# A change to a kernel

A Trainium2 kernel in Tile. Each change is traced through the code before it is run; then its result is given, and at the end why.

## The inputs

From the reference program:

~~~python
D_MODEL = 1024
BATCH = 1
SEQ = 2048
DEPTH = 1
GRID_W = 64
HEAD_DIM = 64
ATTN_WIDTH = D_MODEL // 2
N_HEADS = ATTN_WIDTH // HEAD_DIM
N_KV_HEADS = max(1, N_HEADS // 4)
KV_WIDTH = N_KV_HEADS * HEAD_DIM
CONV_CH = D_MODEL - ATTN_WIDTH
CONV_GROUPS = 8
CONV_GROUP_DIM = CONV_CH // CONV_GROUPS
MIX_WIDTH = ATTN_WIDTH + CONV_CH
IN_COLS = ATTN_WIDTH + 2 * KV_WIDTH + 2 * CONV_CH
CONV_WIDTH = 31
FFN_CONV_WIDTH = 3
D_FF = (11 * D_MODEL // 4 + 127) // 128 * 128
ROPE_THETA = 10000.0
ROPE_FREQS = HEAD_DIM // 4
Q_BLOCK = 128
EPS = 1e-6
ALPHA = (2.0 * DEPTH) ** 0.25
BETA = (8.0 * DEPTH) ** -0.25
kernel_name = "hybrid_attn_conformer_convffn_deepnorm_adaln"
_first_inputs = setup_inputs
_narrow_inputs = setup_inputs
~~~

The reference program's inputs, by name, type and shape:

~~~text
x: float32 [1, 2048, 1024]
c: float32 [1, 1024]
w_ada: float32 [1, 1024, 6144]
b_ada: float32 [1, 6144]
w_in: float32 [1, 1024, 1792]
q_norm_g: float32 [1, 64]
k_norm_g: float32 [1, 64]
conv_dw_w: float32 [1, 31, 512]
conv_dw_b: float32 [1, 512]
conv_ln_g: float32 [1, 512]
conv_ln_b: float32 [1, 512]
w_conv_pw2: float32 [1, 512, 512]
attn_out_g: float32 [1, 8, 64]
conv_out_g: float32 [1, 8, 64]
w_o: float32 [1, 1024, 1024]
ln1_g: float32 [1, 1024]
ln1_b: float32 [1, 1024]
w_up: float32 [1, 1024, 5632]
ffn_dw_w: float32 [1, 3, 5632]
ffn_dw_b: float32 [1, 5632]
w_down: float32 [1, 2816, 1024]
ln2_g: float32 [1, 1024]
ln2_b: float32 [1, 1024]
~~~

## The kernel

This version passes the check below. Parts that the changes do not touch are left out, as marked.

~~~python
from contextlib import ExitStack
import numpy as np
import concourse.bass as bass
import concourse.tile as tile
from concourse import mybir
from concourse._compat import with_exitstack
from concourse.masks import make_identity
F32 = mybir.dt.float32
F32R = mybir.dt.float32r
AF = mybir.ActivationFunctionType
ALU = mybir.AluOpType
AX = mybir.AxisListType.X
PSUM = bass.MemoryType.PSUM
DRAM = bass.MemoryType.DRAM
P = 128
D = 1024
S = 2048
NT = 16
KD = D // P
NH = 8
HD = 64
DFF = 2816
NJ = DFF // P
CW = 31
EPS = 1e-6
ALPHA = 2.0 ** 0.25
@with_exitstack
def layer_kernel(ctx, tc, x, cT, w_ada, b_ada, w_in, qg2, kg2, rope, conv_t, cmask, mmask,
                 conv_b, conv_ln_g, conv_ln_b, w_pw2, attn_g, conv_g, w_o, ln1, w_up,
                 dw_w, dw_b, w_down, ln2, out, upto=99, dbg=None):
    nc = tc.nc
    V, A, G, T, SY = nc.vector, nc.scalar, nc.gpsimd, nc.tensor, nc.sync
    dbg = dbg or {}
    x_v = x.rearrange("(h b r s) d -> h r s b d", h=2, b=64, r=8)
    out_v = out.rearrange("(h b r s) d -> h r s b d", h=2, b=64, r=8)
    def pool(es, name, side="left", space=None):
        kw = dict(space=space) if space is not None else dict(side=side)
        return es.enter_context(tc.tile_pool(name=name, bufs=1, reuse_waits="tile", **kw))
    const = pool(ctx, "const")
    dram = ctx.enter_context(tc.tile_pool(name="dram", bufs=1, space=DRAM))
    q_d = dram.tile([NT, P, 512], F32, name="q_d")
    h_d = dram.tile([NT, P, 512], F32, name="h_d")
    mix_d = dram.tile([KD, P, S], F32, name="mix_d")
    mod_d = dram.tile([4, D], F32, name="mod_d")
    x1_d = dram.tile([NT, P, D], F32, name="x1_d")
    u_d = dram.tile([2, 2, 2, P, 4, 512], F32, name="u_d")
    t_d = dram.tile([2, 4, P, 4, 512], F32, name="t_d")
    g_d = dram.tile([NJ, P, S], F32, name="g_d")
    ident = const.tile([P, P], F32, name="ident")
    make_identity(nc, ident)
    ones = const.tile([P, P], F32, name="ones")
    V.memset(ones, 1.0)
    blk = const.tile([P, 2], F32, name="blk")
# ... lines 54 to 56 left out
    mhalf = const.tile([P, 32], F32, name="mhalf")
    V.memset(mhalf, -0.5)
    agc = const.tile([P, 4], F32, name="agc")
    cgc = const.tile([P, 4], F32, name="cgc")
    clg = const.tile([P, 4], F32, name="clg")
    clb = const.tile([P, 4], F32, name="clb")
    gf = const.tile([P, 2 * NJ], F32, name="gf")
    psx = ExitStack()
    psp = pool(psx, "psp", space=PSUM)
    def bank():
        return psp.tile([P, 512], F32, name="b", bufs=8)
    def load_rows(t, s):
        for i in range(2):
            SY.dma_start(t[i * 64:(i + 1) * 64], x_v[s // 8, s % 8, i])
    def rstd_of(pl, var, n, tag):
        t = pl.tile([P, n], F32, name=tag + "_e", bufs=3)
        V.tensor_scalar(t, var, EPS, None, op0=ALU.add)
        r = pl.tile([P, n], F32, name=tag + "_r", bufs=3)
        G.tensor_tensor(r, t, mhalf[:, 0:n], op=ALU.pow)
        return r
    def ln_stats(pl, src, tag):
        n = src.shape[-1] // 512
        st = pl.tile([P, n, 6], F32, name=tag + "_st", bufs=3)
        for i in range(n):
            V.bn_stats(st[:, i, :], src[:, i * 512:(i + 1) * 512])
        mv = pl.tile([P, 2], F32, name=tag + "_mv", bufs=3)
        V.bn_aggr(mv, st)
        return mv[:, 0:1], rstd_of(pl, mv[:, 1:2], 1, tag)
    def affine(dst, src, mu, r, g, b):
        V.scalar_tensor_tensor(dst, src, mu, g, op0=ALU.subtract, op1=ALU.mult)
        V.scalar_tensor_tensor(dst, dst, r, b, op0=ALU.mult, op1=ALU.add)
    def affine3(pl, dst, src, mu, r, g, b, tag):
        nm = pl.tile([P, 1], F32, name=tag + "_n", bufs=3)
        G.tensor_scalar(nm, mu, r, -1.0, op0=ALU.mult, op1=ALU.mult)
        A.activation(dst, src, AF.Identity, scale=r, bias=nm)
        G.tensor_tensor(dst, dst, g, op=ALU.mult)
        V.tensor_tensor(dst, dst, b, op=ALU.add)
    def mm3(ps, wh, wl, mh, ml, first, last):
        T.matmul(ps, lhsT=wh, rhs=mh, start=first, stop=False)
        T.matmul(ps, lhsT=wh, rhs=ml, start=False, stop=False)
        T.matmul(ps, lhsT=wl, rhs=mh, start=False, stop=last)
    def split(hi, lo, src, eh=None, el=None):
        if eh is None:
            A.activation(hi, src, AF.Copy)
        else:
            eh.tensor_scalar(hi, src, 1.0, 0.0, op0=ALU.mult, op1=ALU.add)
        (el or V).tensor_tensor(lo, src, hi.bitcast(F32), op=ALU.subtract)
    def transpose4(src, w=P):
        ps = bank()
        for i in range(4):
            T.transpose(ps[:, i * P:(i + 1) * P], src(i), ident)
        return ps
    kv = ExitStack()
    kvp = pool(kv, "kvp")
    K1 = kvp.tile([P, 2, S], F32R, name="K1")
    vt = kvp.tile([P, NT, P], F32, name="vt")
    units = [(p, c) for c in range(4) for p in range(4)]
    prep0 = []
    mmk = kvp.tile([P, 2, 4], F32, name="mmk")
    SY.dma_start(mmk[64:72], mmask)
    def drain(gen, n=None):
        while n is None or n > 0:
            if next(gen, "end") == "end":
                return
            n = None if n is None else n - 1
    def unit_prep(pl, p, c, res):
        g = p // 2
        mm = pl.tile([P, 8, 4], F32, name="mm", bufs=2)
        mz = pl.tile([P, 72], F32, name="mz", bufs=2)
        V.memset(mz, 0.0)
        qd = []
        for h in range(2):
            t = pl.tile([P, 4, 2, 64], F32, name="qd", bufs=3)
# ... lines 130 to 134 left out
        for h in range(2):
            ps = transpose4(lambda i: qd[h][:, i].rearrange("p a d -> p (a d)"))
            q1 = pl.tile([P, 512], F32R, name="q1%d" % h, bufs=2)
            q2 = pl.tile([P, 512], F32R, name="q2%d" % h, bufs=2)
# ... lines 139 to 161 left out
    with ExitStack() as ph:
# ... lines 163 to 168 left out
        chunks = {"kv": (512, 256), "q": (0, 512), "g": (1280, 512), "a": (768, 512)}
        def alloc_w(pl, *names):
            for n in names:
                wih[n] = pl.tile([P, KD, chunks[n][1]], F32R, name="wh_" + n)
                wil[n] = pl.tile([P, KD, chunks[n][1]], F32R, name="wl_" + n)
        alloc_w(wi, "kv", "q")
        alloc_w(wi2, "g", "a")
        qgt = wks.tile([P, 2, 64], F32, name="qgt")
        kgt = wks.tile([P, 2, 64], F32, name="kgt")
        cs = wks.tile([P, KD], F32, name="cs")
        row_h = wks.tile([P, D], F32, name="row_h")
        row_s = wks.tile([P, D], F32, name="row_s")
        ste = ExitStack()
        st = pool(ste, "st")
        def t4k(shape=(P, D), stage=False):
            if stage:
                return st.tile(list(shape), F32, name="stage", bufs=10)
            return wks.tile(list(shape), F32, name="x", bufs=3)
        c_sb = wks.tile([P, KD], F32, name="c_sb")
        SY.dma_start(c_sb, cT)
        A.activation(cs, c_sb, AF.Silu)
        def load_x(s):
            xt = t4k()
            load_rows(xt, s)
            return xt
        def load_w(n, stage=False):
            c0, w = chunks[n]
            kk = D // w
            for k in range(0, KD, kk):
                raw = t4k((P, kk, w), stage)
                SY.dma_start(raw, w_in[k * P:(k + kk) * P, c0:c0 + w].rearrange("(k p) c -> p k c", p=P))
                split(wih[n][:, k:k + kk, :], wil[n][:, k:k + kk, :], raw)
        def ada_row(v):
            r = t4k(stage=True)
            SY.dma_start(r[0:1, :], b_ada[0:1, v * D:(v + 1) * D])
            return r
        csb = st.tile([P, KD, P], F32, name="csb")
# ... lines 206 to 208 left out
        acc = row_s
# ... lines 210 to 222 left out
        b1 = ada_row(1)
# ... lines 224 to 234 left out
        def ada_later():
            for i, v in enumerate((2, 3, 4, 5)):
                for h in range(2):
                    c0 = v * D + h * 512
                    acc = wk.tile([P, 512], F32, name="acc", bufs=1)
                    for k in range(KD):
                        raw = wk.tile([P, 512], F32, name="ar", bufs=3)
# ... lines 242 to 247 left out
                    br = wk.tile([P, 512], F32, name="ar", bufs=3)
# ... lines 249 to 261 left out
        def prep(s, xt=None):
            xt = xt if xt is not None else load_x(s)
            mu, r = ln_stats(wk, xt, "ln0")
            affine(xt, xt, mu, r, row_s, row_h)
            uh = wk.tile([P, KD, P], F32R, name="uh", bufs=3)
            ul = wk.tile([P, KD, P], F32R, name="ul", bufs=3)
            for hf in range(2):
                ps = transpose4(lambda i: xt[:, (hf * 4 + i) * P:(hf * 4 + i + 1) * P])
                pv = ps.rearrange("p (k t) -> p k t", t=P)
                split(uh[:, hf * 4:(hf + 1) * 4, :], ul[:, hf * 4:(hf + 1) * 4, :], pv)
            return uh, ul
        def proj(u, n):
            w = chunks[n][1]
            ps = bank()
            for k in range(KD):
                mm3(ps[:, 0:w], u[0][:, k, :], u[1][:, k, :], wih[n][:, k, :], wil[n][:, k, :],
                    k == 0, k == KD - 1)
            return ps
        def rms_rope(ps, n, gt, dst, tag):
            pv = ps.rearrange("p (h d) -> p h d", d=64)
            sq = wk.tile([P, n, 64], F32, name=tag + "a", tag="qa", bufs=1)
            A.activation(sq, pv, AF.Square)
            ss = wk.tile([P, n], F32, name=tag + "ss", bufs=2)
            V.tensor_reduce(ss, sq, axis=AX, op=ALU.add)
            V.tensor_scalar(ss, ss, 1.0 / 64, EPS, op0=ALU.mult, op1=ALU.add)
            r = wk.tile([P, n], F32, name=tag + "rst", bufs=2)
            G.tensor_tensor(r, ss, mhalf[:, 0:n], op=ALU.pow)
            qn = wk.tile([P, n, 64], F32, name=tag + "n", tag="qn", bufs=1)
            V.tensor_tensor(qn, pv, r.unsqueeze(2).broadcast_to([P, n, 64]), op=ALU.mult)
            t1 = wk.tile([P, n, 64], F32, name=tag + "b", tag="qa", bufs=1)
# ... lines 292 to 299 left out
        def keys(s, u):
            rt = wk.tile([P, 2, 64], F32, name="rt", bufs=2)
            SY.dma_start(rt, rope[:, s, :, :])
            gq = wk.tile([P, 2, 64], F32, name="gq", bufs=4)
            gk = wk.tile([P, 2, 64], F32, name="gk", bufs=2)
            G.tensor_tensor(gq, rt, qgt, op=ALU.mult)
            G.tensor_tensor(gk, rt, kgt, op=ALU.mult)
            ps = proj(u, "kv")
            A.activation(vt[:, s, :], ps[:, 128:256], AF.Copy)
            kr = wk.tile([P, 2, 64], F32, name="kr", bufs=2)
            rms_rope(ps[:, 0:128], 2, gk, kr, "k")
            return gq, kr
        def keys_end(s, kr):
            kp = bank()[:, 0:2 * P].rearrange("p (g t) -> p g t", g=2)
            for g in range(2):
                kd = wk.tile([P, 2, 64], F32, name="kd", bufs=2)
                G.tensor_scalar(kd, kr[:, g:g + 1, :].broadcast_to([P, 2, 64]), 1.0, 0.0,
                                op0=ALU.mult, op1=ALU.add)
                T.transpose(kp[:, g, :], kd.rearrange("p a d -> p (a d)"), ident)
            dst = K1[:, :, s * P:(s + 1) * P]
            A.activation(dst, kp, AF.Copy)
            V.tensor_tensor(dst[64:128], kp[64:128], dst[64:128].bitcast(F32), op=ALU.subtract)
        def queries(s, u, gq):
            ps = proj(u, "q")
            qr = wk.tile([P, 8, 64], F32, name="qr", tag="qr", bufs=3)
            rms_rope(ps, 8, gq, qr, "q")
            SY.dma_start(q_d[s], qr.rearrange("p h d -> p (h d)"))
        def glu(s, u):
            pg = proj(u, "g")
            yield
            sg = wk.tile([P, 512], F32, name="sg", tag="qr", bufs=3)
            A.activation(sg, pg, AF.Sigmoid)
            pa = proj(u, "a")
            V.tensor_tensor(sg, pa, sg, op=ALU.mult)
            SY.dma_start(h_d[s], sg)
            yield
# ... lines 336 to 338 left out
        wk = pool(ph, "wkA")
# ... lines 340 to 344 left out
        bg = ada_later()
# ... lines 346 to 389 left out
    ph = ExitStack()
    at = pool(ph, "at")
    wk = pool(ph, "wkB")
    K2 = at.tile([P, 2, S], F32R, name="K2")
# ... lines 394 to 397 left out
    def rescale(pl, o, gain, r):
        rb = pl.tile([P, 4, 2, 64], F32, name="rb", bufs=1)
        A.activation(rb, r.rearrange("p (i h) -> p i h", h=2).unsqueeze(3).broadcast_to([P, 4, 2, 64]), AF.Copy)
        ps = transpose4(lambda i: rb[:, i].rearrange("p h d -> p (h d)"))
        V.scalar_tensor_tensor(o, o, gain, ps, op0=ALU.mult, op1=ALU.mult)
    def unit_end(p, c, po, lp, ld):
        o = wk.tile([P, 512], F32, name="o", bufs=2)
        A.activation(o, po, AF.Copy)
        V.tensor_tensor(lp, lp, ld, op=ALU.add)
        osq = wk.tile([P, 512], F32, name="osq", bufs=1)
        A.activation(osq, o, AF.Square)
        ls = wk.tile([P, 8], F32, name="ls", bufs=2)
        yield
        yield
        pl = bank()
        for i in range(2):
            T.matmul(pl[i * 64:(i + 1) * 64, :], lhsT=ones[:, 0:64], rhs=lp[:, i, :], start=True, stop=True)
        l2 = wk.tile([P, 512], F32, name="l2", bufs=1)
        A.activation(l2, pl, AF.Square, scale=EPS ** 0.5)
        V.tensor_tensor(osq, osq, l2, op=ALU.add)
        yield
        yield
        st = bank()
# ... lines 421 to 424 left out
        for _ in range(5):
# ... lines 426 to 429 left out
    def unit_main(p, c, q, step, pvs):
# ... lines 431 to 433 left out
        lp = wk.tile([P, 2, 512], F32, name="lp", bufs=1)
        ld = wk.tile([P, 2, 512], F32, name="ld", bufs=1)
        first = {}
        for kt in range(NT):
            k1 = K1[:, g, kt * P:(kt + 1) * P]
            k2 = K2[0:72, g, kt * P:(kt + 1) * P]
            pr = wk.tile([P, 2, 512], F32, name="pr", bufs=5)
# ... lines 441 to 448 left out
            def pv(kt=kt, pr=pr):
                for i in range(2):
                    T.matmul(po[i * 64:(i + 1) * 64, :], lhsT=vt[:, kt, g * 64:(g + 1) * 64],
                             rhs=pr[:, i, :], start=kt == 0, stop=kt == NT - 1)
                if kt == NT - 1:
                    ends.append(unit_end(p, c, po, lp, ld))
# ... lines 455 to 466 left out
    rows = {}
    wrx = ExitStack()
    mixes = {}
    def load_wo():
        wr = pool(wrx, "wr", "right")
        wp = pool(wox, "wpC", "right")
        g1 = wp.tile([P, D], F32, name="row_g1")
        SY.dma_start(g1, mod_d[0:1].broadcast_to([P, D]))
        for k in range(KD):
            raw = wp.tile([P, D], F32, name="rw", bufs=1)
            SY.dma_start(raw, w_o[k * P:(k + 1) * P, :])
            woh.append(wp.tile([P, D], F32R, name="woh%d" % k))
            wol.append(wp.tile([P, D], F32R, name="wol%d" % k))
# ... lines 480 to 485 left out
        def load_mix(t):
            raw = wp.tile([P, KD, P], F32, name="mr", bufs=1)
            SY.dma_start(raw, mix_d[:, :, t * P:(t + 1) * P].rearrange("k p t -> p k t"))
            mh = wp.tile([P, KD, P], F32R, name="mh", bufs=2)
            ml = wp.tile([P, KD, P], F32R, name="ml", bufs=2)
            split(mh, ml, raw, None, G)
            mixes[t] = mh, ml
        mixes["load"] = load_mix
        mixes["raw"] = [wr.tile([P, KD, P], F32, name="wr%d" % i) for i in range(2)]
# ... lines 495 to 497 left out
    def conv_work():
        ce = ExitStack()
        cv = pool(ce, "cv", "right")
        cm = cv.tile([P, 8], F32, name="cm")
        SY.dma_start(cm, cmask)
        cb = cv.tile([P, 512], F32, name="cb")
        SY.dma_start(cb, conv_b.broadcast_to([P, 512]))
        hc = cv.tile([P, NT, 512], F32, name="hc")
# ... lines 506 to 511 left out
        def front(g4):
            ct = c1.tile([P, 4, 48], F32, name="ct", bufs=2)
            SY.dma_start(ct, conv_t[:, g4 * 4:(g4 + 1) * 4, :])
            hT = c1.tile([P, 4, 130], F32, name="hT", bufs=2)
            G.memset(hT[:, :, 0:1], 0.0)
            G.memset(hT[:, :, 129:130], 0.0)
            hg = c1.tile([P, 4, NT, 8], F32, name="hg", bufs=2)
            A.activation(hg.rearrange("p g s c -> p s g c"),
                         hc[:, :, g4 * 32:(g4 + 1) * 32].rearrange("p s (g c) -> p s g c", c=8), AF.Copy)
            tz = c1.tile([P, 4, 48, 8], F32, name="tz", bufs=2)
# ... lines 522 to 524 left out
            return hT, hg, tz
        def mid(hT, hg, tz):
            pq = transpose4(lambda i: hg[:, i].rearrange("p s c -> p (s c)"))
            A.activation(hT[:, :, 1:129], pq.rearrange("p (g b) -> p g b", g=4), AF.Copy)
# ... lines 529 to 555 left out
        pwh = c2.tile([P, 4, 512], F32R, name="pwh")
        pwl = c2.tile([P, 4, 512], F32R, name="pwl")
        for k in range(4):
            raw = c2.tile([P, 512], F32, name="raw", bufs=1)
# ... lines 560 to 562 left out
        for c in range(4):
            yh = c2.tile([P, 4, 512], F32R, name="yh", bufs=1)
            yl = c2.tile([P, 4, 512], F32R, name="yl", bufs=1)
            y = c2.tile([P, 4, 512], F32, name="y", bufs=1)
# ... lines 567 to 575 left out
            for k in range(4):
                th = c2.tile([P, 512], F32, name="th", bufs=2)
# ... lines 578 to 582 left out
            ot = c2.tile([P, 4, 512], F32, name="ot", bufs=1)
            rs = c2.tile([P, 4, 8], F32, name="rs", bufs=1)
            for m in range(4):
# ... lines 586 to 592 left out
                osq = c2.tile([P, 512], F32, name="cq", bufs=1)
# ... lines 594 to 620 left out
    def start_prep(i):
        if i < len(units):
            res = []
            gen = unit_prep(wk, *units[i], res)
            next(gen)
            preps.append((gen, res))
# ... lines 627 to 629 left out
    pvs = []
    def step():
        for e in list(ends):
            if next(e, "end") == "end":
                ends.remove(e)
        if preps:
            drain(preps[0][0], 2 if state["n"] % 3 == 0 else 1)
        if state["unit"] > 0:
            drain(conv, 1)
        state["n"] += 1
# ... lines 640 to 650 left out
    def out_mm(t):
        res = []
        mh, ml = mixes.pop(t)
        for n in range(2):
            sl = slice(n * 512, (n + 1) * 512)
            ps = bank()
            for k in range(KD):
                mm3(ps, mh[:, k, :], ml[:, k, :], woh[k][:, sl], wol[k][:, sl], k == 0, k == KD - 1)
                for e in list(ends):
                    next(e, None)
            res.append(ps)
        return res
    pend = [out_mm(0), out_mm(1)]
    for e in ends:
        drain(e)
    ph.close()
    kv.close()
    if upto < 2:
        SY.dma_start(dbg["mix_d"], mix_d)
        wox.close()
        wrx.close()
        psx.close()
        return
    b1x = ExitStack()
    b2x = ExitStack()
    b1 = pool(b1x, "b1")
    md = b1.tile([P, 2, KD], F32, name="md")
    dww = b1.tile([P, 3, 2 * NJ], F32, name="dww")
    dwb = b1.tile([P, 2 * NJ], F32, name="dwb")
    hs0 = b1.tile([P, 2 * NJ], F32, name="hs0")
    hs1 = b1.tile([P, 2 * NJ], F32, name="hs1")
    ys = b1.tile([P, 2 * NJ], F32, name="ys")
    ops = {}
    opools = {}
    def refill(i, h, pl, eng=None):
        bp, n = (b1, 6) if i < 3 else (opools["b2"], 8)
        o3 = [bp.tile([P, 3, 512], F32R, name="o3", bufs=n) for _ in range(2)]
        o1 = [bp.tile([P, 512], F32R, name="o1", bufs=n) for _ in range(2)]
        ops[i] = [[o3[x][:, k] for k in range(3)] + [o1[x]] for x in range(2)]
        src = (u_d[h, 0, 0], t_d[h, 1], u_d[h, 1, 0], t_d[h, 2], t_d[h, 0], t_d[h, 3], u_d[h, 1, 1])[i]
        hi, lo = ops[i]
        for k in range(4):
            st = pl.tile([P, 512], F32, name="stg", bufs=2)
            SY.dma_start(st, src[:, k])
            split(hi[k], lo[k], st, None, G if k == 3 else V)
            yield
    def combine(h, pl, n):
        for k in range(4):
            b = {}
            for i in (0, 1):
                for j in (0, 1):
                    b[i, j] = pl.tile([P, 512], F32, name="cb", bufs=n)
                    SY.dma_start(b[i, j], u_d[h, i, j, :, k])
            yield
            for i, x, y in ((0, (0, 0), (0, 1)), (2, (0, 1), (1, 1)), (1, (1, 1), (0, 0)), (3, (1, 0), (1, 1))):
                if i == 0 or i == 2:
                    G.tensor_tensor(b[x], b[y], b[x], op=ALU.subtract)
                else:
                    G.tensor_tensor(b[x], b[x], b[y], op=ALU.subtract)
                SY.dma_start(t_d[h, i, :, k], b[x])
                yield
    def load_up(n):
        j = n % NJ
        for i, t in enumerate(mixes["raw"]):
            c0 = (1 - i) * DFF + j * P
            SY.dma_start(t, w_up[:, c0:c0 + P].rearrange("(k p) c -> p k c", p=P))
    cx = ExitStack()
    wk = pool(cx, "wkC")
    cs2 = ExitStack()
    lg = wk.tile([P, D], F32, name="lg")
    lb = wk.tile([P, D], F32, name="lb")
    SY.dma_start(lg, ln1[0:1].broadcast_to([P, D]))
    SY.dma_start(lb, ln1[1:2].broadcast_to([P, D]))
    for i, v in enumerate((1, 2)):
        SY.dma_start(md[:, i], mod_d[v].rearrange("(k p) -> p k", p=P))
    SY.dma_start(dww, dw_w)
    SY.dma_start(dwb, dw_b)
    def load_xt(t):
        xt = wk.tile([P, D], F32, name="xt", bufs=3)
        load_rows(xt, t)
        return xt
    def norm1(t, pss, xt):
        z = wk.tile([P, D], F32, name="z", bufs=2)
        for n in range(2):
            sl = slice(n * 512, (n + 1) * 512)
            V.scalar_tensor_tensor(z[:, sl], xt[:, sl], ALPHA, pss[n], op0=ALU.mult, op1=ALU.add)
        mu, r = ln_stats(wk, z, "l1")
        affine3(wk, z, z, mu, r, lg, lb, "l1")
        SY.dma_start(x1_d[t], z)
        mu, r = ln_stats(wk, z, "l2")
        nm = wk.tile([P, 1], F32, name="l2_n", bufs=3)
        G.tensor_scalar(nm, mu, r, -1.0, op0=ALU.mult, op1=ALU.mult)
        A.activation(xt, z, AF.Identity, scale=r, bias=nm)
    def second_in(t, xt):
        h, r = divmod(t, 8)
        ut = wk.tile([P, KD, P], F32, name="ut", bufs=1)
        for hf in range(2):
            ps = transpose4(lambda i: xt[:, (hf * 4 + i) * P:(hf * 4 + i + 1) * P])
            for i in range(4):
                k = hf * 4 + i
                A.activation(ut[:, k], ps[:, i * P:(i + 1) * P], AF.Identity, scale=md[:, 1, k:k + 1],
                             bias=md[:, 0, k:k + 1])
            c0 = r % 4 * P
            SY.dma_start(u_d[h, hf, r // 4, :, :, c0:c0 + P], ut[:, hf * 4:hf * 4 + 4])
    stg = pool(cs2, "stgC")
    def ahead():
        load_up(0)
        yield from combine(0, stg, 4)
        for i in range(3):
            yield from refill(i, 0, stg)
    bg = ahead()
    xs = {t: load_xt(t) for t in range(3)}
    for t in range(NT):
        if t >= 2:
            pss = out_mm(t)
        else:
            pss = pend[t]
        if t + 2 < NT:
            mixes["load"](t + 2)
        norm1(t, pss, xs[t])
        if t >= 10:
            drain(bg, 6)
        if t >= 2:
            second_in(t - 2, xs.pop(t - 2))
            if t + 1 < NT:
                xs[t + 1] = load_xt(t + 1)
    drain(bg)
    cs2.close()
    wox.close()
    opools["b2"] = pool(b2x, "b2", "right")
    if upto < 3:
        second_in(NT - 2, xs[NT - 2])
        second_in(NT - 1, xs[NT - 1])
        SY.dma_start(dbg["x1_d"], x1_d)
        SY.dma_start(dbg["u_d"], u_d)
        for e in (b2x, wrx, cx, b1x, psx):
            e.close()
        return
    dx = ExitStack()
    ws = pool(dx, "wsD", "right")
    dl = ExitStack()
    NB = 960
    wops = {}
    def wtiles(n, i):
        wops[n, i] = [ws.tile([P, 4, P], F32R, name="w" + x, bufs=7) for x in "hl"]
        return wops[n, i]
    def wprep(n):
        rg, rv = mixes["raw"]
        s = [ws.tile([P, 4, P], F32, name="s%d" % i, bufs=1) for i in range(4)]
        G.tensor_tensor(s[0], rv[:, 0:4], rv[:, 4:8], op=ALU.add)
        split(*wtiles(n, 0), rg[:, 0:4])
        yield
        G.tensor_tensor(s[1], s[0], rg[:, 0:4], op=ALU.subtract)
        split(*wtiles(n, 1), s[1])
        yield
        G.tensor_tensor(s[2], rg[:, 0:4], rv[:, 0:4], op=ALU.subtract)
        split(*wtiles(n, 2), rg[:, 4:8])
        yield
        G.tensor_tensor(s[3], rg[:, 4:8], s[1], op=ALU.subtract)
        split(*wtiles(n, 3), s[2])
        yield
        split(*wtiles(n, 4), s[0])
        yield
        split(*wtiles(n, 5), rv[:, 4:8])
        if n + 1 < 2 * NJ:
            load_up(n + 1)
        yield
        split(*wtiles(n, 6), s[3])
        yield
    def product(ps, a, b, nk, first):
        for k in range(nk):
            for x, y in ((0, 0), (0, 1), (1, 0)):
                T.matmul(ps, lhsT=a[x][:, k, :], rhs=b[y][k], start=first and k == 0 and (x, y) == (0, 0),
                         stop=k == nk - 1 and x == 1, skip_group_check=True)
    def evac(q, z, hg, hv):
        X, Y, Z = z["b"]
        if q == 0:
            z["p1"] = ws.tile([P, 512], F32, name="p1", bufs=1)
            A.activation(z["p1"], X, AF.Copy)
        elif q == 1:
            z["u2"] = ws.tile([P, 512], F32, name="u2", bufs=1)
            V.tensor_tensor(z["u2"], Y, z["p1"], op=ALU.add)
        elif q == 2:
            A.activation(hg[:, 0:512], X, AF.Copy)
        elif q == 3:
            z["u3"] = ws.tile([P, 512], F32, name="u3", bufs=1)
            V.tensor_tensor(z["u3"], Y, z["p1"], op=ALU.add)
        elif q == 4:
            V.tensor_tensor(hv[:, 512:], Z, z["u3"], op=ALU.add)
        elif q == 5:
            V.tensor_tensor(hv[:, 0:512], Y, z["p1"], op=ALU.add)
        else:
            V.tensor_tensor(hg[:, 512:], Z, z["u2"], op=ALU.add)
    def taps(y, hh, h, ch):
        w0, w1, w2 = (dww[:, i, ch:ch + 1] for i in range(3))
        def add(dst, src, w):
            V.scalar_tensor_tensor(y[:, dst], hh[:, src], w, y[:, dst], op0=ALU.mult, op1=ALU.add)
        A.activation(y, hh, AF.Identity, bias=dwb[:, ch:ch + 1], scale=w1)
        add(slice(64, 1024), slice(0, 960), w0)
        yield
        add(slice(0, 960), slice(64, 1024), w2)
        yield
        add(slice(1, 64), slice(960, 1023), w0)
        add(slice(960, 1023), slice(1, 64), w2)
        if h == 0:
            V.tensor_copy(hs0[:, ch:ch + 1], hh[:, 1023:1024])
            V.tensor_copy(ys[:, ch:ch + 1], y[:, 1023:1024])
        else:
            V.scalar_tensor_tensor(y[:, 0:1], hs0[:, ch:ch + 1], w0, y[:, 0:1], op0=ALU.mult, op1=ALU.add)
            V.tensor_copy(hs1[:, ch:ch + 1], hh[:, 0:1])
    def post(n, hg, hv):
        h, j = divmod(n, NJ)
        yg = opools["wkD"].tile([P, 1024], F32, name="y", bufs=3)
        yield from taps(yg, hg, h, NJ + j)
        A.activation(yg, yg, AF.Gelu)
        yv = opools["wkD"].tile([P, 1024], F32, name="y", bufs=3)
        yield from taps(yv, hv, h, j)
        yield
        V.tensor_tensor(yv, yv, yg, op=ALU.mult)
        SY.dma_start(g_d[j, :, h * 1024:(h + 1) * 1024], yv)
    bnk = "XYXYZYZ"
    drain(wprep(0))
    prev = None
    comb = None
    for n in range(2 * NJ):
        h, j = divmod(n, NJ)
        z = {}
        hg = ws.tile([P, 1024], F32, name="hg", bufs=1)
        banks = {}
        z["b"] = [None] * 3
        wp = wprep(n + 1) if n + 1 < 2 * NJ else iter(())
        for q in range(7):
            x = bnk[q]
            if n == 0 and q < 4:
                drain(refill(3 + q, 0, ws))
            first = x not in banks
            if first:
                banks[x] = z["b"]["XYZ".index(x)] = bank()
            product(banks[x], wops.pop((n, q)), ops[q], 4, first)
            if q == 4:
                if n == 0:
                    second_in(NT - 1, xs[NT - 1])
                    cx.close()
                    opools["wkD"] = pool(dl, "wkD")
                hv = opools["wkD"].tile([P, 1024], F32, name="hv", bufs=1)
            evac(q, z, hg, hv if q in (4, 5) else None)
            next(wp, None)
            if prev is not None:
                next(prev, None)
            if n == NJ - 1:
                drain(refill(q, 1, ws))
            if comb is not None:
                next(comb, None)
            if n == 0 and q == 1:
                second_in(NT - 2, xs[NT - 2])
        if n == 0:
            comb = combine(1, opools["wkD"], 4)
        if prev is not None:
            drain(prev)
        prev = post(n, hg, hv)
    drain(prev)
    V.tensor_tensor(gf, hs1, dww[:, 2, :], op=ALU.mult)
    V.tensor_tensor(ys, ys, gf, op=ALU.add)
    A.activation(gf[:, NJ:], ys[:, NJ:], AF.Gelu)
    V.tensor_tensor(gf[:, 0:NJ], ys[:, 0:NJ], gf[:, NJ:], op=ALU.mult)
    dl.close()
    dx.close()
    b2x.close()
    wrx.close()
    b1x.close()
    psx.close()
    if upto < 4:
        SY.dma_start(dbg["g_d"], g_d)
        SY.dma_start(dbg["gf"], gf)
        return
    with ExitStack() as ph:
        wp = pool(ph, "wpE", "right")
        wk = pool(ph, "wkE")
        pp = pool(ph, "ppE", space=PSUM)
        HJ = NJ // 2
        acc = [wk.tile([P, D], F32, name="acc", bufs=NT) for _ in range(NT)]
        rows = {}
        for n, src in (("g2", mod_d[3:4]), ("lg", ln2[0:1]), ("lb", ln2[1:2])):
            rows[n] = wk.tile([P, D], F32, name="r2_" + n)
        for hf in range(2):
            wd = []
            for j in range(HJ):
                raw = wp.tile([P, D], F32, name="r4", bufs=2)
                SY.dma_start(raw, w_down[(hf * HJ + j) * P:(hf * HJ + j + 1) * P, :])
                wh = wp.tile([P, D], F32R, name="wdh", bufs=HJ)
                wl = wp.tile([P, D], F32R, name="wdl", bufs=HJ)
                split(wh, wl, raw)
                wd.append((wh, wl))
            if hf == 0:
                for n, src in (("g2", mod_d[3:4]), ("lg", ln2[0:1]), ("lb", ln2[1:2])):
                    SY.dma_start(rows[n], src.broadcast_to([P, D]))
            for s in range(NT):
                gr = wk.tile([P, HJ, P], F32, name="gr", bufs=2)
                SY.dma_start(gr, g_d[hf * HJ:(hf + 1) * HJ, :, s * P:(s + 1) * P].rearrange("j p t -> p j t"))
                if s == 7:
                    V.tensor_copy(gr[:, :, 127], gf[:, hf * HJ:(hf + 1) * HJ])
                gh = wk.tile([P, HJ, P], F32R, name="gh", bufs=2)
                gl = wk.tile([P, HJ, P], F32R, name="gl", bufs=2)
                split(gh, gl, gr)
                pss = [pp.tile([P, 512], F32, name="pd", bufs=8) for _ in range(2)]
                for j in range(HJ):
                    for n in range(2):
                        sl = slice(n * 512, (n + 1) * 512)
                        mm3(pss[n], gh[:, j, :], gl[:, j, :], wd[j][0][:, sl], wd[j][1][:, sl],
                            j == 0, j == HJ - 1)
                for n in range(2):
                    sl = slice(n * 512, (n + 1) * 512)
                    if hf == 0:
                        A.activation(acc[s][:, sl], pss[n], AF.Copy)
                    else:
                        V.tensor_tensor(acc[s][:, sl], pss[n], acc[s][:, sl], op=ALU.add)
                if hf == 0:
                    continue
                z = acc[s]
                x1 = wp.tile([P, D], F32, name="r4", bufs=2)
                SY.dma_start(x1, x1_d[s])
                V.tensor_tensor(z, z, rows["g2"], op=ALU.mult)
                V.scalar_tensor_tensor(z, x1, ALPHA, z, op0=ALU.mult, op1=ALU.add)
                mu, r = ln_stats(wk, z, "l3")
                affine(z, z, mu, r, rows["lg"], rows["lb"])
                for i in range(2):
                    SY.dma_start(out_v[s // 8, s % 8, i], z[i * 64:(i + 1) * 64])
def _tables():
    row = np.repeat(np.arange(S // 64, dtype=np.float32), 64)
    col = np.tile(np.arange(64, dtype=np.float32), S // 64)
    inv = np.float32(10000.0) ** (-np.arange(16, dtype=np.float32) / np.float32(16))
    ar, ac = row[:, None] * inv, col[:, None] * inv
    cos = np.concatenate([np.cos(ar), np.cos(ar), np.cos(ac), np.cos(ac)], 1)
    sin = np.concatenate([-np.sin(ar), np.sin(ar), -np.sin(ac), np.sin(ac)], 1)
    rope = np.stack([cos, sin], 1).astype(np.float32).reshape(2, 64, 8, 2, 2, 64)
    rope = rope.transpose(3, 1, 0, 2, 4, 5).reshape(P, NT, 2, 64)
    cmask = (np.arange(P)[:, None] % 8 == np.arange(8)).astype(np.float32)
    mmask = np.zeros((8, 2, 4), np.float32)
    for h in range(2):
        for i in range(4):
            mmask[h * 4 + i, h, i] = 1
    return rope, cmask, mmask
def _layout(i):
    f = {n: np.asarray(a) for n, a in i.items()}
    rope, cmask, mmask = _tables()
    sw = np.arange(64).reshape(2, 2, 16)[:, ::-1].reshape(64)
    def cols(a):
        return a.reshape(-1, P).T
    qg, kg = f["q_norm_g"][0], f["k_norm_g"][0]
    ww = np.pad(f["conv_dw_w"][0], ((16, 17), (0, 0)))
# ... lines 1001 to 1003 left out
    a = dict(
# ... lines 1005 to 1009 left out
        attn_g=cols(f["attn_out_g"][0].reshape(-1)), conv_g=cols(f["conv_out_g"][0].reshape(-1)),
        w_o=f["w_o"][0], ln1=np.concatenate([f["ln1_g"], f["ln1_b"]]), w_up=f["w_up"][0],
        dw_w=f["ffn_dw_w"][0].reshape(3, 2 * NJ, P).transpose(2, 0, 1), dw_b=cols(f["ffn_dw_b"][0]),
        w_down=f["w_down"][0], ln2=np.concatenate([f["ln2_g"], f["ln2_b"]]))
    return {n: np.ascontiguousarray(v) for n, v in a.items()}
def kernel(**inputs):
    import concourse.bacc as _bacc
    from concourse.bass_utils import run_bass_kernel_spmd as _run
    nc = _bacc.Bacc("TRN2", target_bir_lowering=False, num_devices=1)
    arrays, args = {}, {}
    for name, a in _layout(inputs).items():
        arrays[f"in_{name}_dram"] = a
        args[name] = nc.dram_tensor(f"in_{name}_dram", a.shape, mybir.dt.from_np(a.dtype), kind="ExternalInput").ap()
    out = nc.dram_tensor("out_0_dram", (S, D), F32, kind="ExternalOutput").ap()
    with tile.TileContext(nc, schedule_with_timeline_sim=True) as tc:
        layer_kernel(tc, out=out, **args)
    r = _run(nc, [arrays], core_ids=[0])
    return r.results[0]["out_0_dram"].reshape(1, S, D)
~~~

## The check

Each version is built for the chip and then run in the instruction-level simulator with its race detector on. The run must end, and the outputs must be finite and agree with the reference within bounds. A version can fail by a data race, a semaphore race, a deadlock, NaN or inf, wrong values, a read of memory that it has not written, or a refusal by the build. The simulator fills memory that was never written with NaN and refuses most reads of bytes that still belong to an earlier tile. Tile gives a tile its slot at its first write; tiles of one tag take their slots in the order in which the code first writes them, while other ready work may be reordered; a deadlock over slots is found when the kernel is built.

## Change 1, to the kernel above

~~~diff
--- before.py
+++ after.py
@@ -46,6 +46,7 @@
     u_d = dram.tile([2, 2, 2, P, 4, 512], F32, name="u_d")
     t_d = dram.tile([2, 4, P, 4, 512], F32, name="t_d")
     g_d = dram.tile([NJ, P, S], F32, name="g_d")
+    w_d = dram.tile([7, P, NJ // 2, 512], F32, name="w_d")
     ident = const.tile([P, P], F32, name="ident")
     make_identity(nc, ident)
     ones = const.tile([P, P], F32, name="ones")
@@ -709,11 +710,32 @@
                     G.tensor_tensor(b[x], b[x], b[y], op=ALU.subtract)
                 SY.dma_start(t_d[h, i, :, k], b[x])
                 yield
-    def load_up(n):
-        j = n % NJ
-        for i, t in enumerate(mixes["raw"]):
-            c0 = (1 - i) * DFF + j * P
-            SY.dma_start(t, w_up[:, c0:c0 + P].rearrange("(k p) c -> p k c", p=P))
+    NU = 2 * NJ
+    HJ = NJ // 2
+    chunks = [(0, 2), (2, 5), (5, 8), (8, 11)]
+    phases = [(0, 0), (0, 1), (0, 2), (0, 3), (1, 3), (1, 0), (1, 1), (1, 2)]
+    sets = [(ph, e) for ph in range(8) for e in range(4)]
+    def chunk_of(n):
+        ph, e = sets[n - NU]
+        p, c = phases[ph]
+        return p * 4 + e, chunks[c]
+    def load_left(n):
+        rg, rv = mixes["raw"]
+        if n < NU:
+            j = n % NJ
+            for i, t in enumerate((rg, rv)):
+                c0 = (1 - i) * DFF + j * P
+                SY.dma_start(t, w_up[:, c0:c0 + P].rearrange("(k p) c -> p k c", p=P))
+            return
+        t, (j0, j1) = chunk_of(n)
+        m = j1 - j0
+        for i, r in enumerate((rg, rv)):
+            c0 = (t + 8 * i) * P
+            for x in range(2):
+                SY.dma_start(r[:, x * m:(x + 1) * m],
+                             g_d[x * HJ + j0:x * HJ + j1, :, c0:c0 + P].rearrange("j p t -> p j t"))
+                if t == 7 and i == 0:
+                    V.tensor_copy(r[:, x * m:(x + 1) * m, P - 1], gf[:, x * HJ + j0:x * HJ + j1])
     cx = ExitStack()
     wk = pool(cx, "wkC")
     cs2 = ExitStack()
@@ -754,7 +776,7 @@
             SY.dma_start(u_d[h, hf, r // 4, :, :, c0:c0 + P], ut[:, hf * 4:hf * 4 + 4])
     stg = pool(cs2, "stgC")
     def ahead():
-        load_up(0)
+        load_left(0)
         yield from combine(0, stg, 4)
         for i in range(3):
             yield from refill(i, 0, stg)
@@ -791,56 +813,62 @@
     dl = ExitStack()
     NB = 960
     wops = {}
-    def wtiles(n, i):
-        wops[n, i] = [ws.tile([P, 4, P], F32R, name="w" + x, bufs=7) for x in "hl"]
-        return wops[n, i]
     def wprep(n):
         rg, rv = mixes["raw"]
-        s = [ws.tile([P, 4, P], F32, name="s%d" % i, bufs=1) for i in range(4)]
-        G.tensor_tensor(s[0], rv[:, 0:4], rv[:, 4:8], op=ALU.add)
-        split(*wtiles(n, 0), rg[:, 0:4])
-        yield
-        G.tensor_tensor(s[1], s[0], rg[:, 0:4], op=ALU.subtract)
-        split(*wtiles(n, 1), s[1])
-        yield
-        G.tensor_tensor(s[2], rg[:, 0:4], rv[:, 0:4], op=ALU.subtract)
-        split(*wtiles(n, 2), rg[:, 4:8])
-        yield
-        G.tensor_tensor(s[3], rg[:, 4:8], s[1], op=ALU.subtract)
-        split(*wtiles(n, 3), s[2])
-        yield
-        split(*wtiles(n, 4), s[0])
-        yield
-        split(*wtiles(n, 5), rv[:, 4:8])
-        if n + 1 < 2 * NJ:
-            load_up(n + 1)
-        yield
-        split(*wtiles(n, 6), s[3])
+        m = 4 if n < NU else chunk_of(n)[1][1] - chunk_of(n)[1][0]
+        s = [ws.tile([P, 4, P], F32, name="s%d" % i, bufs=1)[:, 0:m] for i in range(2)]
+        a11, a12, a21, a22 = rg[:, 0:m], rg[:, m:2 * m], rv[:, 0:m], rv[:, m:2 * m]
+        def put(i, src):
+            w = [ws.tile([P, 4, P], F32R, name="w" + x, bufs=7)[:, 0:m] for x in "hl"]
+            wops[n, i] = w
+            split(*w, src)
+        G.tensor_tensor(s[0], a21, a22, op=ALU.add)
+        put(0, a11)
+        yield
+        G.tensor_tensor(s[1], s[0], a11, op=ALU.subtract)
+        put(1, s[1])
+        yield
+        G.tensor_tensor(a21, a11, a21, op=ALU.subtract)
+        put(2, a12)
+        yield
+        G.tensor_tensor(a12, a12, s[1], op=ALU.subtract)
+        put(3, a21)
+        yield
+        put(4, s[0])
+        yield
+        put(5, a22)
+        yield
+        put(6, a12)
+        if n + 1 < NU + 32:
+            load_left(n + 1)
         yield
     def product(ps, a, b, nk, first):
         for k in range(nk):
             for x, y in ((0, 0), (0, 1), (1, 0)):
                 T.matmul(ps, lhsT=a[x][:, k, :], rhs=b[y][k], start=first and k == 0 and (x, y) == (0, 0),
                          stop=k == nk - 1 and x == 1, skip_group_check=True)
-    def evac(q, z, hg, hv):
+    def evac(q, z, c):
         X, Y, Z = z["b"]
-        if q == 0:
-            z["p1"] = ws.tile([P, 512], F32, name="p1", bufs=1)
-            A.activation(z["p1"], X, AF.Copy)
-        elif q == 1:
-            z["u2"] = ws.tile([P, 512], F32, name="u2", bufs=1)
-            V.tensor_tensor(z["u2"], Y, z["p1"], op=ALU.add)
-        elif q == 2:
-            A.activation(hg[:, 0:512], X, AF.Copy)
-        elif q == 3:
-            z["u3"] = ws.tile([P, 512], F32, name="u3", bufs=1)
-            V.tensor_tensor(z["u3"], Y, z["p1"], op=ALU.add)
-        elif q == 4:
-            V.tensor_tensor(hv[:, 512:], Z, z["u3"], op=ALU.add)
-        elif q == 5:
-            V.tensor_tensor(hv[:, 0:512], Y, z["p1"], op=ALU.add)
+        if q in (0, 1, 3):
+            t = ws.tile([P, 512], F32, name=("p1", "u2", "", "u3")[q], bufs=1)
+            if q == 0:
+                z["p1"] = t
+                A.activation(t, X, AF.Copy)
+            else:
+                V.tensor_tensor(t, Y, z["p1"], op=ALU.add)
+                z["u2" if q == 1 else "u3"] = t
+            if z["add"]:
+                x = c[((1, 0), (0, 1), None, (1, 1))[q]]
+                G.tensor_tensor(x, x, t, op=ALU.add)
+            return
+        at, ps, u = {2: ((0, 0), X, None), 4: ((1, 1), Z, "u3"), 5: ((1, 0), Y, "p1"), 6: ((0, 1), Z, "u2")}[q]
+        x = c[at]
+        if z["add"]:
+            V.tensor_tensor(x, ps, x, op=ALU.add)
+        elif u is None:
+            A.activation(x, ps, AF.Copy)
         else:
-            V.tensor_tensor(hg[:, 512:], Z, z["u2"], op=ALU.add)
+            V.tensor_tensor(x, ps, z[u], op=ALU.add)
     def taps(y, hh, h, ch):
         w0, w1, w2 = (dww[:, i, ch:ch + 1] for i in range(3))
         def add(dst, src, w):
@@ -868,113 +896,144 @@
         yield
         V.tensor_tensor(yv, yv, yg, op=ALU.mult)
         SY.dma_start(g_d[j, :, h * 1024:(h + 1) * 1024], yv)
+    def down_ops():
+        wkD = opools["wkD"]
+        g2 = wkD.tile([P, D], F32, name="g2")
+        SY.dma_start(g2, mod_d[3:4].broadcast_to([P, D]))
+        yield
+        for j in range(HJ):
+            b = {}
+            for i in (0, 1):
+                for k in (0, 1):
+                    b[i, k] = wkD.tile([P, 512], F32, name="cb", bufs=4)
+                    SY.dma_start(b[i, k], w_down[(i * HJ + j) * P:(i * HJ + j + 1) * P, k * 512:(k + 1) * 512])
+            yield
+            for i, k in ((0, 0), (0, 1), (1, 1), (1, 0)):
+                G.tensor_tensor(b[i, k], b[i, k], g2[:, k * 512:(k + 1) * 512], op=ALU.mult)
+                if (i, k) != (0, 1):
+                    SY.dma_start(w_d[{(0, 0): 0, (1, 1): 6, (1, 0): 2}[i, k], :, j], b[i, k])
+                yield
+            for i, x, y, f in ((4, (0, 0), (0, 1), 1), (3, (0, 1), (1, 1), 1), (1, (1, 1), (0, 0), 0),
+                               (5, (1, 0), (1, 1), 0)):
+                u, v = (b[y], b[x]) if f else (b[x], b[y])
+                G.tensor_tensor(b[x], u, v, op=ALU.subtract)
+                SY.dma_start(w_d[i, :, j], b[x])
+                yield
+    def refill_down(i, c):
+        j0, j1 = chunks[c]
+        bp, n = (b1, 6) if i < 3 else (opools["b2"], 8)
+        o3 = [bp.tile([P, 3, 512], F32R, name="o3", bufs=n) for _ in range(2)]
+        ops[i] = [[o3[x][:, k] for k in range(j1 - j0)] for x in range(2)]
+        for k in range(j1 - j0):
+            st = ws.tile([P, 512], F32, name="stg", bufs=2)
+            SY.dma_start(st, w_d[i, :, j0 + k])
+            split(ops[i][0][k], ops[i][1][k], st)
     bnk = "XYXYZYZ"
+    ND = NU + 32
+    bg = {}
+    def run_set(n, m, z, blocks, step):
+        wp = wprep(n + 1) if n + 1 < ND else iter(())
+        z["b"] = [None] * 3
+        for q in range(7):
+            x = "XYZ".index(bnk[q])
+            first = z["b"][x] is None
+            if first:
+                z["b"][x] = bank()
+            product(z["b"][x], wops.pop((n, q)), ops[q], m, first)
+            evac(q, z, blocks(q))
+            next(wp, None)
+            step(q)
     drain(wprep(0))
-    prev = None
-    comb = None
-    for n in range(2 * NJ):
+    prev = iter(())
+    for n in range(NU):
         h, j = divmod(n, NJ)
-        z = {}
-        hg = ws.tile([P, 1024], F32, name="hg", bufs=1)
-        banks = {}
-        z["b"] = [None] * 3
-        wp = wprep(n + 1) if n + 1 < 2 * NJ else iter(())
-        for q in range(7):
-            x = bnk[q]
-            if n == 0 and q < 4:
-                drain(refill(3 + q, 0, ws))
-            first = x not in banks
-            if first:
-                banks[x] = z["b"]["XYZ".index(x)] = bank()
-            product(banks[x], wops.pop((n, q)), ops[q], 4, first)
+        hh = {"g": ws.tile([P, 1024], F32, name="hg", bufs=1)}
+        if n == 0:
+            drain(refill(3, 0, ws))
+        def blocks(q):
             if q == 4:
                 if n == 0:
                     second_in(NT - 1, xs[NT - 1])
                     cx.close()
                     opools["wkD"] = pool(dl, "wkD")
-                hv = opools["wkD"].tile([P, 1024], F32, name="hv", bufs=1)
-            evac(q, z, hg, hv if q in (4, 5) else None)
-            next(wp, None)
-            if prev is not None:
-                next(prev, None)
+                hh["v"] = opools["wkD"].tile([P, 1024], F32, name="hv", bufs=1)
+            return {(i, k): hh[x][:, k * 512:(k + 1) * 512] for i, x in enumerate("gv") if x in hh for k in (0, 1)}
+        def step(q):
+            next(prev, None)
             if n == NJ - 1:
                 drain(refill(q, 1, ws))
-            if comb is not None:
-                next(comb, None)
+            if n == NU - 1:
+                refill_down(q, phases[0][1])
+            if n == 0 and q < 3:
+                drain(refill(4 + q, 0, ws))
+            if "c" in bg:
+                next(bg["c"], None)
             if n == 0 and q == 1:
                 second_in(NT - 2, xs[NT - 2])
+        run_set(n, 4, {"add": False}, blocks, step)
         if n == 0:
-            comb = combine(1, opools["wkD"], 4)
-        if prev is not None:
-            drain(prev)
-        prev = post(n, hg, hv)
+            bg["c"] = combine(1, opools["wkD"], 4)
+        if n == NJ:
+            bg["c"] = down_ops()
+        drain(prev)
+        prev = post(n, hh["g"], hh["v"])
     drain(prev)
+    drain(bg["c"])
     V.tensor_tensor(gf, hs1, dww[:, 2, :], op=ALU.mult)
     V.tensor_tensor(ys, ys, gf, op=ALU.add)
     A.activation(gf[:, NJ:], ys[:, NJ:], AF.Gelu)
     V.tensor_tensor(gf[:, 0:NJ], ys[:, 0:NJ], gf[:, NJ:], op=ALU.mult)
     dl.close()
-    dx.close()
-    b2x.close()
-    wrx.close()
-    b1x.close()
-    psx.close()
-    if upto < 4:
-        SY.dma_start(dbg["g_d"], g_d)
-        SY.dma_start(dbg["gf"], gf)
-        return
-    with ExitStack() as ph:
-        wp = pool(ph, "wpE", "right")
-        wk = pool(ph, "wkE")
-        pp = pool(ph, "ppE", space=PSUM)
-        HJ = NJ // 2
-        acc = [wk.tile([P, D], F32, name="acc", bufs=NT) for _ in range(NT)]
-        rows = {}
-        for n, src in (("g2", mod_d[3:4]), ("lg", ln2[0:1]), ("lb", ln2[1:2])):
-            rows[n] = wk.tile([P, D], F32, name="r2_" + n)
-        for hf in range(2):
-            wd = []
-            for j in range(HJ):
-                raw = wp.tile([P, D], F32, name="r4", bufs=2)
-                SY.dma_start(raw, w_down[(hf * HJ + j) * P:(hf * HJ + j + 1) * P, :])
-                wh = wp.tile([P, D], F32R, name="wdh", bufs=HJ)
-                wl = wp.tile([P, D], F32R, name="wdl", bufs=HJ)
-                split(wh, wl, raw)
-                wd.append((wh, wl))
-            if hf == 0:
-                for n, src in (("g2", mod_d[3:4]), ("lg", ln2[0:1]), ("lb", ln2[1:2])):
-                    SY.dma_start(rows[n], src.broadcast_to([P, D]))
-            for s in range(NT):
-                gr = wk.tile([P, HJ, P], F32, name="gr", bufs=2)
-                SY.dma_start(gr, g_d[hf * HJ:(hf + 1) * HJ, :, s * P:(s + 1) * P].rearrange("j p t -> p j t"))
-                if s == 7:
-                    V.tensor_copy(gr[:, :, 127], gf[:, hf * HJ:(hf + 1) * HJ])
-                gh = wk.tile([P, HJ, P], F32R, name="gh", bufs=2)
-                gl = wk.tile([P, HJ, P], F32R, name="gl", bufs=2)
-                split(gh, gl, gr)
-                pss = [pp.tile([P, 512], F32, name="pd", bufs=8) for _ in range(2)]
-                for j in range(HJ):
-                    for n in range(2):
-                        sl = slice(n * 512, (n + 1) * 512)
-                        mm3(pss[n], gh[:, j, :], gl[:, j, :], wd[j][0][:, sl], wd[j][1][:, sl],
-                            j == 0, j == HJ - 1)
-                for n in range(2):
-                    sl = slice(n * 512, (n + 1) * 512)
-                    if hf == 0:
-                        A.activation(acc[s][:, sl], pss[n], AF.Copy)
-                    else:
-                        V.tensor_tensor(acc[s][:, sl], pss[n], acc[s][:, sl], op=ALU.add)
-                if hf == 0:
-                    continue
-                z = acc[s]
-                x1 = wp.tile([P, D], F32, name="r4", bufs=2)
-                SY.dma_start(x1, x1_d[s])
-                V.tensor_tensor(z, z, rows["g2"], op=ALU.mult)
-                V.scalar_tensor_tensor(z, x1, ALPHA, z, op0=ALU.mult, op1=ALU.add)
-                mu, r = ln_stats(wk, z, "l3")
-                affine(z, z, mu, r, rows["lg"], rows["lb"])
-                for i in range(2):
-                    SY.dma_start(out_v[s // 8, s % 8, i], z[i * 64:(i + 1) * 64])
+    wk = pool(dl, "wkE")
+    lg = wk.tile([P, D], F32, name="lg")
+    lb = wk.tile([P, D], F32, name="lb")
+    SY.dma_start(lg, ln2[0:1].broadcast_to([P, D]))
+    SY.dma_start(lb, ln2[1:2].broadcast_to([P, D]))
+    acc = {}
+    nacc = [0]
+    def load_acc(t):
+        for x in range(2):
+            for k in range(2):
+                i = nacc[0] % 16
+                nacc[0] += 1
+                pl, name, bufs = (b1, "o1", 6) if i < 6 else (opools["b2"], "o1", 8) if i < 14 else (wk, "o1", 2)
+                a = pl.tile([P, 512], F32, name="ac", tag=name, bufs=bufs)
+                SY.dma_start(a, x1_d[t + 8 * x, :, k * 512:(k + 1) * 512])
+                A.activation(a, a, AF.Copy, scale=ALPHA)
+                acc[t, x, k] = a
+    def finish(t, x, fast):
+        a = [acc.pop((t, x, k)) for k in range(2)]
+        st = wk.tile([P, 2, 6], F32, name="l3_st", bufs=3)
+        for k in range(2):
+            V.bn_stats(st[:, k, :], a[k])
+        mv = wk.tile([P, 2], F32, name="l3_mv", bufs=3)
+        V.bn_aggr(mv, st)
+        mu, r = mv[:, 0:1], rstd_of(wk, mv[:, 1:2], 1, "l3")
+        for k in range(2):
+            sl = slice(k * 512, (k + 1) * 512)
+            if fast:
+                affine(a[k], a[k], mu, r, lg[:, sl], lb[:, sl])
+            else:
+                affine3(wk, a[k], a[k], mu, r, lg[:, sl], lb[:, sl], "l3")
+            for i in range(2):
+                SY.dma_start(out_v[x, t, i, :, sl], a[k][i * 64:(i + 1) * 64])
+    load_acc(0)
+    for n in range(NU, ND):
+        ph, e = sets[n - NU]
+        t, (j0, j1) = chunk_of(n)
+        if ph % 4 == 0 and e < 3:
+            load_acc(t + 1)
+        def step(q):
+            if e == 3 and ph < 7 and phases[ph + 1][1] != phases[ph][1]:
+                refill_down(q, phases[ph + 1][1])
+            if ph % 4 == 3 and q >= 5:
+                finish(t, 6 - q, n == ND - 1)
+        run_set(n, j1 - j0, {"add": True}, lambda q: {(x, k): acc[t, x, k] for x in range(2) for k in range(2)
+                                                      if (t, x, k) in acc}, step)
+        if ph == 3 and e == 3:
+            load_acc(4)
+    for e in (dl, dx, b2x, wrx, b1x, psx):
+        e.close()
 def _tables():
     row = np.repeat(np.arange(S // 64, dtype=np.float32), 64)
     col = np.tile(np.arange(64, dtype=np.float32), S // 64)
~~~

### Trace

1. The hunks, in order.
- `w_d`: new DRAM tile `[7, P, 11, 512]`.
- `load_up` becomes `load_left`, with `chunks`, `phases`, `sets` and `chunk_of`. It also reads `g_d` and `gf` into the two `mixes["raw"]` tiles.
- `ahead` calls `load_left(0)`.
- `wprep`: tiles `s2` and `s3` go, `a21` and `a12` are overwritten in place, widths become `m`, and the next load moves behind `put(6)`.
- `evac`: blocks come from a dict `c`, with an adding mode.
- `down_ops`, `refill_down` and `run_set` are new. `down_ops` takes a 4 KiB `g2` and the tag `cb` in `wkD`; `refill_down` takes tag `o3`.
- The up loop is rewritten over `run_set`.
- The old down phase (`wpE`, `wkE`, `ppE`) is removed. 32 seven-product sets with `load_acc` and `finish` replace it, using slots of tag `o1`, PSUM tag `b`, and a new `wkE`.

2. Rebound names. `chunks` was a dict read by `proj`, `load_w` and `alloc_w`; `bg`, `step`, `acc`, `ph`, `lg`, `lb` and `wk` are also rebound in one function scope. Does a later call see the wrong object? Projections belong to the first phase. `norm1` (reads `lg`, `lb`, `wk`) ends with the `NT` loop, and `drain(bg)` precedes `bg = {}`. `second_in` reads `wk` last at n=0, while `wk = pool(dl, "wkE")` comes after the up loop. No printed late use remains.

3. `wprep` algebra. s0 = a21+a22 and s1 = s0−a11. Then `G.tensor_tensor(a21, a11, a21, op=ALU.subtract)` replaces old s2; both readers of the original a21 need it only through s0, already traced. `put(2, a12)` splits the original a12 before `G.tensor_tensor(a12, a12, s[1], ...)`, and `put(6, a12)` takes the new one, formerly s3. All seven left operands are the former ones. The reload follows `put(6)`, so no split is overtaken in program order, and Tile tracks these SBUF hazards.

4. Weight slots. Each of `wh`, `wl` has 7 slots. `drain(wprep(0))` fills seven; in set n, `product` pops `(n, q)`, then `next(wp)` writes `(n+1, q)`. Every new write comes after the last read of one old tile. The seventh `next` executes `put(6)` and the load, so no set is left short. Closed.

5. `load_left` in the down sets. At n=44: t=0, m=2, `rg[:,0:2]` from j 0..1 and `rg[:,2:4]` from j 11..12, columns 0..127; `rv` takes columns 1024..1151. The load is traced in set 42, at q=6, because `wprep(43)` runs there and ends with `load_left(44)`. Are those rows written by then? The latest is j=12 of h=1, n=34, whose `post` is drained at the end of set 35. Set 45 loads the same j range in set 43. The j=21 row comes from `post(43)`, drained by `drain(prev)` before the down loop; the first reader of j=21 is ph=3 (chunk 8..11). For m=3, 2m=6 ≤ 8.

6. The token fix. Old code patched column 127 of s=7 from `gf`. New code does so for `t == 7 and i == 0`, with indices 0·11+j0 and 11+j0, at most 21. t=7 occurs only in ph 4 to 7, whose loads are traced after both halves of `gf` are formed. The copy precedes the splits of that raw tile.

7. `evac`, add False. q=2 writes (0,0) from X; q=4 (1,1) from Z+u3; q=5 (1,0) from Y+p1; q=6 (0,1) from Z+u2. With rows g, v and column halves, these equal the former `hg`/`hv` targets. At q<4 `hh` has only "g", and nothing indexes "v" until `blocks(4)` creates it.

8. `evac`, add True. q=0 adds p1 to (1,0); q=1 adds u2 to (0,1); q=3 adds u3 to (1,1); later V adds the bank alone. The sums match step 7 plus the old value. GpSimd operands `x`, `t` are both SBUF; each V operation has one PSUM input. The Trainium skill's PSUM page forbids GpSimd on PSUM and two PSUM tensor inputs on VectorE; neither occurs. X, Y and Z still get `start` only on their first product, each in its own `bank()`, so later products add to the live partial sum.

9. Right operands. `refill` order is B11, t1, B21, t2, t0, t3, B22. In `down_ops`, scaled B11, B22, B21 go to indices 0, 6, 2. Then index 4 = B12−B11, index 3 = B22−B12, index 1 = B22−index 4, index 5 = B21−index 1. This equals `combine` (t0, t2, t1, t3). Scaling column block k by `g2` commutes with the product, replacing the old `z * g2`. `g2` reads `mod_d[3:4]`, the old source; its writer in `ada_later` is left out.

10. Is `w_d` complete before `refill_down(q, 0)` at n=43? Its generator has 1 + 11·9 = 100 yields and starts after n=22; sets 23 onward advance it seven at a time, so it ends by set 37. `combine(1)` has 20 yields and ends by set 3, before replacement at n=22 and before h=1 refills at n=21. The first set's refills moved to `4 + q` after q=0..2, so ops 4, 5, 6 exist before use, and op 3 before the set.

11. `o3` slots: 6 in `b1` (ops 0..2), 8 in `b2` (ops 3..6). `refill_down(q)` takes two after `product` q, the old pair's last read. It happens at n=43 and at e=3 of ph 0, 1, 2, 4, 5, 6; ph 3 to 4 keeps chunk 3. For m=2 only k 0 and 1 are both written and read. Closed.

12. `o1` slots under `ac`: 16 halves per cycle, 6+8+2. All o1 reads end with set 43, and `load_acc(0)` follows. t=0..3 use all sixteen. Does t=4 find a free slot? Its indices 0..3 are `b1`; t=0's tiles finish in ph=3, e=0, and `load_acc(4)` follows ph=3, e=3. t=5..7 load in ph=4 e=0..2, after everything from t=1..3 is finished. No cycle.

13. `finish` order. In ph 3 and 7, x=1 finishes at q=5, after (1,1) at q=4 and (1,0) at q=5. Popping is safe: the q=6 lambda filters by presence and `evac` needs (0,1), still present. x=0 finishes at q=6. `out_v[x, t, i, :, sl]` is [64, 512], the old `out_v[s // 8, s % 8, i]` cut by columns; `x1_d[t + 8 * x]` matches s. All 8·2 row tiles are stored once.

14. Space and pool order. `wkD` grows by `g2`, 4 KiB per partition; `ws` loses `s2`, `s3`, 2·2 KiB. Net zero. The late `wkE` is about 12 KiB (lg and lb 8, o1 4, small statistics) where 28 KiB of `wkD` was released. This counts `tag="o1"` as sharing the slots of `name="o1"`; an unshared tag would add 12 and 16 KiB. Closing `dl, dx, b2x, wrx, b1x, psx` keeps each side nested.

15. Old slot pressure on `hg` (bufs=1): the q=2 write still comes before `next(prev)` third trip reads the previous one. The V reads of the older tile do not depend on the new write, and the order evac, `wp`, `prev` is unchanged line for line, so no new dependence closes a cycle there.

16. Weighing. No step ended in a fault. The riskiest access is the read of `g_d` before the last `post`; it is closed by the chunk order, with j=21 first read in ph=3, after `drain(prev)`. Residual doubt lies in slot scheduling and in accuracy of the subtractive scheme over a longer contraction, though each operand keeps its high and low parts. The forecast is a pass.

Verdict before the run: it passes the check (chance of passing: 86 in 100).

### Result

The version passed the check.

## Why change 1 passed

A near version produced NaN or inf:

~~~text
NonfiniteError: g_d_67 has 32768 nan elements, 100%
~~~

From that version to this one:

~~~diff
--- before.py
+++ after.py
@@ -713,6 +713,6 @@
     NU = 2 * NJ
     HJ = NJ // 2
-    chunks = [(0, 3), (3, 6), (6, 9), (9, 11)]
-    phases = [(0, 3), (0, 0), (0, 1), (0, 2), (1, 2), (1, 3), (1, 0), (1, 1)]
+    chunks = [(0, 2), (2, 5), (5, 8), (8, 11)]
+    phases = [(0, 0), (0, 1), (0, 2), (0, 3), (1, 3), (1, 0), (1, 1), (1, 2)]
     sets = [(ph, e) for ph in range(8) for e in range(4)]
     def chunk_of(n):
~~~

The place most likely to break is the first down-phase read of `g_d`. `load_left(44)` is traced at the end of `wprep(43)`, during set 42, before the last up blocks are stored. With `chunks = [(0, 2), (2, 5), (5, 8), (8, 11)]` and phase `(0, 0)` first, it reads j 0, 1, 11 and 12. The latest is j=12 of h=1, stored by `post(34)` and drained in set 35. Chunk `(8, 11)`, with j=20 and 21, is first loaded for n=56, in set 54, after `drain(prev)`.

The near version begins with `(0, 3)`, chunk `(9, 11)`. Its `load_left(44)`, with x=1 and i=1, reads j=20 and 21 at columns 1024 to 1151. Their h=1 halves come from `post(42)` and `post(43)`, both traced later. That DMA moves 128·2·128 = 32768 elements, none written: the message's count and its 100%. `load_left(45)` would find j=20 already stored, so only half NaN, which leaves `load_left(44)`. The message does not name the instruction, but no other read of `g_d` in the near version has 32768 elements that are all unwritten.

The deciding rule, which the message bears out, is that Tile orders a read only after writes already traced, and never-written DRAM reads as NaN.

The trace in hindsight. The forecast was right. Step 5 decided it: it placed `load_left(44)` in set 42 and named j=12 as the latest row, and step 16 named this access as the riskiest.

Step 3 is false in "both readers of the original a21 need it only through s0": the readers are the add into `s[0]` and the overwriting subtraction `a11 − a21`, which reads a21 directly. The in-place write is still sound.

The pass settles the doubt of step 14 about space, and those of step 16 (slots and accuracy) for the simulator; a chip run is not run. Step 9 rests partly on `ada_later`, left out, for `mod_d[3:4]`.

To carry over. When a prefetch runs ahead of a phase boundary through a DRAM scratch tensor, find the iteration in which each load is traced and check that every block it reads was stored in an earlier traced instruction; the chunk order may be what guarantees it.
